# A change to a kernel

A Trainium2 kernel in raw Bass. Each change is traced through the code before it is run; then its result is given, and at the end why.

## The inputs

From the reference program:

~~~python
D_MODEL = 2048
BATCH = 1
SEQ = 256
DEPTH = 1
CHUNK = 64
NORM_EPS = 1e-6
RWKV_HEAD_DIM = 64
RWKV_HEADS = D_MODEL // RWKV_HEAD_DIM
RWKV_DECAY_LORA = 96
RWKV_AAA_LORA = 96
RWKV_GATE_LORA = 256
RWKV_GN_EPS = 64e-5
GDN_HEAD_DIM = 128
GDN_HEADS = D_MODEL // GDN_HEAD_DIM
GDN_CONV = 4
D_FF = -(-8 * D_MODEL // (3 * 256)) * 256
RWKV_SPLITS = (D_MODEL, D_MODEL, D_MODEL, RWKV_DECAY_LORA, RWKV_AAA_LORA, RWKV_GATE_LORA)
RWKV_COLS = sum(RWKV_SPLITS)
IN_SPLITS = (RWKV_COLS, 3 * D_MODEL, D_MODEL, GDN_HEADS, GDN_HEADS, D_MODEL, D_MODEL)
IN_COLS = sum(IN_SPLITS)
kernel_name = 'hybrid_rwkv7_gdn_sandwich_block'
_drawn_inputs = setup_inputs
def setup_inputs(seed: int = 0) -> dict:
    key = jax.random.key(seed)
    ks = jax.random.split(key, 26)
    L, D = DEPTH, D_MODEL
    nrm = lambda kk, shape, s: s * jax.random.normal(kk, shape, jnp.float32)
    gain = lambda kk, shape: 1.0 + nrm(kk, shape, 0.05)
    dt = jnp.exp(jax.random.uniform(ks[21], (L, GDN_HEADS), jnp.float32, math.log(1e-3), math.log(1e-1)))
    return {
        'x': nrm(ks[0], (BATCH, SEQ, D), 1.0),
        'norm_mix_pre': gain(ks[1], (L, D)),
        'norm_mix_post': gain(ks[2], (L, D)),
        'norm_ffn_pre': gain(ks[3], (L, D)),
        'norm_ffn_post': gain(ks[4], (L, D)),
        'w_in': nrm(ks[5], (L, D, IN_COLS), D ** -0.5),
        'rwkv_mix': jax.random.uniform(ks[6], (L, RWKV_COLS), jnp.float32),
        'rwkv_w0': jnp.linspace(-5.0, 1.0, D, dtype=jnp.float32)[None, :] + nrm(ks[7], (L, D), 0.1),
        'rwkv_w2': nrm(ks[8], (L, RWKV_DECAY_LORA, D), 0.1 * RWKV_DECAY_LORA ** -0.5),
        'rwkv_a0': nrm(ks[9], (L, D), 0.1),
        'rwkv_a2': nrm(ks[10], (L, RWKV_AAA_LORA, D), 0.1 * RWKV_AAA_LORA ** -0.5),
        'rwkv_g2': nrm(ks[11], (L, RWKV_GATE_LORA, D), RWKV_GATE_LORA ** -0.5),
        'rwkv_k_k': 0.85 + nrm(ks[12], (L, D), 0.05),
        'rwkv_k_a': gain(ks[13], (L, D)),
        'rwkv_r_k': nrm(ks[14], (L, RWKV_HEADS, RWKV_HEAD_DIM), 0.1),
        'rwkv_ln_w': gain(ks[15], (L, D)),
        'rwkv_ln_b': nrm(ks[16], (L, D), 0.02),
        'gdn_conv_w': nrm(ks[17], (L, GDN_CONV, 3 * D), GDN_CONV ** -0.5),
        'gdn_a_log': jnp.log(jax.random.uniform(ks[18], (L, GDN_HEADS), jnp.float32, 1.0, 16.0)),
        'gdn_dt_bias': dt + jnp.log(-jnp.expm1(-dt)),
        'gdn_norm_w': gain(ks[19], (L, GDN_HEAD_DIM)),
        'w_out': nrm(ks[20], (L, D, D), D ** -0.5),
        'ffn_w_gate': nrm(ks[22], (L, D, D_FF), D ** -0.5),
        'ffn_w_up': nrm(ks[23], (L, D, D_FF), D ** -0.5),
        'ffn_w_down': nrm(ks[24], (L, D_FF, D), D_FF ** -0.5),
    }
def setup_inputs(seed=0):
    import zlib
    import numpy as np
    out = dict(_drawn_inputs(seed))
    spreads = {}
    factors = {'rwkv_w2': 8.0, 'rwkv_k_k': 4.411, 'rwkv_ln_b': 5.102}
    for name, (base, spread) in spreads.items():
        noise = np.random.default_rng([zlib.crc32(name.encode()), seed]).standard_normal(out[name].shape)
        drawn = base * np.exp(spread * noise) if base else spread * noise
        out[name] = jnp.asarray(drawn.astype(out[name].dtype))
    for name, factor in factors.items():
        out[name] = (out[name] * factor).astype(out[name].dtype)
    return out
~~~

## The kernel

This version passes the check below. Parts that the changes do not touch are left out, as marked.

~~~python
from contextlib import ExitStack
import math
import numpy as np
import concourse.bass as bass
from concourse import mybir
F32 = mybir.dt.float32
F32R = mybir.dt.float32r
I32 = mybir.dt.int32
ALU = mybir.AluOpType
ACT = mybir.ActivationFunctionType
AX = mybir.AxisListType
P = 128
D = 2048
T = 256
NT = T // P
KC = D // P
NU = D // P
CH = 64
RH = 64
BK = 32
# ... lines 21 to 32 left out
PW = 384
# ... lines 34 to 60 left out
    def after(self, name, unit=0, lag=0):
        return unit * self.n + (self.names.index(name) + 1 - lag * self.n)
    def step(self, name, ins):
        ins.then_inc(self.sem, self.at(name))
# ... lines 65 to 68 left out
    def step(ins):
        name = next(names)
        done.step(name, ins)
        dve.wait_ge(done.sem, done.after(name, unit, lag))
# ... lines 73 to 83 left out
    def after(name):
        dve.wait_ge(done.sem, done.after(name))
# ... lines 86 to 102 left out
def build(nc, a, out):
    with ExitStack() as ctx:
# ... lines 105 to 108 left out
        ps = ctx.enter_context(nc.psum_tensor("ps", [P, 8, 512], F32))
        xh = sb("xh", [P, KC, T], F32R)
        xl = sb("xl", [P, KC, T], F32R)
        ident = sb("ident", [P, P])
# ... lines 113 to 116 left out
        stage = sb("stage", [P, 3 * 8 * PW])
        hi_all = sb("hi_all", [P, QBUF * 2 * PW], F32R)
        lo_all = sb("lo_all", [P, QBUF * 2 * PW], F32R)
# ... lines 120 to 129 left out
        tiles = sem("tiles")
# ... lines 131 to 143 left out
        raw = [stage[:, 8 * PW * i:8 * PW * (i + 1)].rearrange("p (k n) -> p k n", k=8) for i in range(3)]
        pu = mb("pu", [P, NT, 3 * PW])
        hi, lo = ([x[:, 2 * PW * i:2 * PW * (i + 1)].rearrange("p (k n) -> p k n", k=2) for i in range(QBUF)]
# ... lines 147 to 156 left out
        lev = mb("lev", [P, 4, BK])
        lev64 = mb("lev64", [P, CH])
        eye = mb("eye", [P, BK])
# ... lines 160 to 174 left out
        def load_unit_weights(sp, u, parts=range(6)):
            for i in parts:
# ... lines 177 to 179 left out
                for seg, col in enumerate(columns(j, u)):
# ... lines 181 to 215 left out
        def project(pe, u, q):
            j = q // 8
            pe.wait_ge(lo_ready, count(u, q + 1))
            for t in range(NT):
                if q % 8 == 0 and u + j > 0:
                    pe.wait_ge(pass_out, taken(3 * u + j - 1, t))
                for k in range(2):
                    last = product(ps[:, 6 + t, 0:PW], 2 * (q % 8) + k, t, hi[q % QBUF][:, k, :], lo[q % QBUF][:, k, :])
# ... lines 224 to 231 left out
        def take_out(act, u, j):
            for t in range(NT):
# ... lines 234 to 237 left out
                nc.scalar.activation(pu[:, t, (j % 3) * PW:(j % 3 + 1) * PW], ps[:, 6 + t, 0:PW], ACT.Copy,
                                     scale=rx[:, t:t + 1]).then_inc(pass_out, 1)
# ... lines 240 to 298 left out
        def out_pe(pe, n, bank, kc0, first, emptied=None, tell=False):
# ... lines 300 to 314 left out
        def out_part_pe(pe, n):
# ... lines 316 to 318 left out
            if g == 0 and p == 5:
                wait(pe, AB, "o3", NU - 1)
# ... lines 321 to 377 left out
        pre_act = Steps(sem("pre_act"), ["first", "hi0"] + [f"{x}{g + i}" for g in range(7) for i, x in enumerate(("sq", "hi"))] + ["sq7"]
                        + ["un0", "un1", "un2", "un3", "tlw", "tla", "tlg", "beta", "alog", "exp", "ln"])
        pre_pe = Steps(sem("pre_pe"), ["n1"] + [f"x{g}" for g in range(6)] + ["par", "x6", "x7", "lora"])
        XAT = (0, 256, 512, 1024, 1536, 2048)
        def transpose_x_pe(pe, done, src, read_out, groups=G8, bank=0):
            for g in groups:
                if g >= 4:
                    pe.wait_ge(read_out.sem, read_out.after(f"lo{g - 4}"))
                for k in range(2):
                    for t in range(NT):
                        last = nc.tensor.transpose(ps[:, bank + g % 4, k * T + t * P:k * T + (t + 1) * P],
                                                   src[:, t, (2 * g + k) * P:(2 * g + k + 1) * P], ident[:])
                done.step(f"x{g}", last)
        def transpose_x_act(act, done, turned, weight, groups=G8, bank=0):
            for g in groups:
                act.wait_ge(turned.sem, turned.after(f"x{g}"))
                for k in range(2):
                    kc = 2 * g + k
                    last = nc.scalar.activation(xh[:, kc, :], ps[:, bank + g % 4, k * T:(k + 1) * T], ACT.Copy,
                                                scale=par[:, weight, kc:kc + 1])
# ... lines 398 to 457 left out
        def load_gate(eng, u):
            g2 = a["rwkv_g2"][0].rearrange("(k p) n -> p k n", p=P)
            eng.dma_start(g2s[:], g2[:, :, bass.ds(u * P, P)]).then_inc(gate_in, 16)
# ... lines 461 to 466 left out
        with ExitStack() as c1:
# ... lines 468 to 486 left out
            def rows(v):
                return v.rearrange("(u p) -> u p", p=P)
            mix = a["rwkv_mix"][0]
            with nc.Block() as block:
                @block.sync
                def _(sp):
# ... lines 493 to 495 left out
                    def load_rows():
                        sp.dma_start(prow[1][96:112, :], rows(a["norm_mix_pre"][0])).then_inc(rows_in, 16)
                        sp.dma_start(prow[1][112:128, :], rows(a["norm_ffn_pre"][0])).then_inc(rows_in, 16)
                        for i in range(2):
                            sp.dma_start(prow[1][48 * i:48 * i + 48, :], rows(conv[i])).then_inc(rows_in, 16)
                            sp.dma_start(prow[2][48 * i:48 * i + 48, :], rows(conv[2 + i])).then_inc(rows_in, 16)
                        for i, v in enumerate(vecs):
                            sp.dma_start(prow[0][16 * i:16 * i + 16, :], rows(v)).then_inc(rows_in, 16)
                    def load_small():
                        with nc.allow_non_contiguous_dma(reason="a few hundred single values"):
                            for i, (c0, n) in enumerate(lora_cols):
# ... lines 507 to 513 left out
                        load_gate(sp, 0)
# ... lines 515 to 543 left out
                def _(pool):
# ... lines 545 to 555 left out
                    chain(nc.gpsimd.memset(ident[:], 0.0))
                    keep(ident[:], [[-1, P]], 0, 1, ALU.not_equal, 1.0)
# ... lines 558 to 565 left out
                    def fold(dst, tile):
                        chain(nc.gpsimd.tensor_tensor(dst, tile[:, 0:BK], tile[:, BK:2 * BK], ALU.add))
                        for q in (2, 3):
                            chain(nc.gpsimd.tensor_tensor(dst, dst, tile[:, BK * q:BK * q + BK], ALU.add))
# ... lines 570 to 581 left out
                    fold(eye[:], ident)
# ... lines 583 to 595 left out
                def _(act):
                    A, D_, Pe = pre_act, pre_dve, pre_pe
                    act.dma_start(nrow, rows(a["norm_mix_pre"][0])).then_inc(norm_in, 16)
# ... lines 599 to 620 left out
                    for t in range(NT):
                        act.wait_ge(D_.sem, D_.after(f"rxz2{t}"))
                        nc.scalar.activation(lp[:, t, :], ps[:, 4 + t, 0:LW], ACT.Copy, scale=rx[:, t:t + 1]
# ... lines 624 to 626 left out
                    act.wait_ge(Pe.sem, Pe.after("lora"))
                    act.wait_ge(D_.sem, D_.after("lomm3"))
                    for i, (_, n) in enumerate(lora_cols):
                        A.step(f"un{i}", nc.scalar.activation(
                            lf[0:n, i, :], ps[0:n, i // 2, (i % 2) * T:(i % 2 + 1) * T], ACT.Copy,
                            scale=lomm[0:n, i:i + 1]))
# ... lines 633 to 635 left out
                    A.step("tlw", nc.scalar.activation(tlw[:], lf[0:LORA_W, 0, :], ACT.Tanh))
                    A.step("tla", nc.scalar.activation(tla[:], lf[0:LORA_A, 1, :], ACT.Copy))
                    split_hi(act, 0, 6)
                    A.step("tlg", nc.scalar.activation(tlg[:], lf[:, 2:4, :], ACT.Tanh, scale=0.5))
                    act.wait_ge(pass_out, 2)
                    A.step("beta", nc.scalar.activation(bg[:, :, 0, :], lp[:, :, 448:464], ACT.Tanh, scale=0.5))
# ... lines 642 to 655 left out
                def _(dve):
                    A, D_, Pe = pre_act, pre_dve, pre_pe
                    def step(name, ins):
                        D_.step(name, ins)
                        dve.wait_ge(D_.sem, D_.after(name))
# ... lines 661 to 676 left out
                    step("sum", nc.vector.tensor_reduce(ss[:], ssc[:], AX.X, ALU.add))
# ... lines 678 to 682 left out
                    for i, (_, n) in enumerate(lora_cols):
# ... lines 684 to 688 left out
                    for i, (_, n) in enumerate(lora_cols):
# ... lines 690 to 714 left out
                def _(pe):
                    A, D_, Pe = pre_act, pre_dve, pre_pe
                    def warm(n):
                        for _ in range(n):
                            nc.tensor.transpose(ps[:, 6, 0:P], ident[:], ident[:])
# ... lines 720 to 722 left out
                    Pe.step("n1", nc.tensor.transpose(ps[:, 7, 3 * P:3 * P + KC], nrow, ident[0:KC, 0:KC]))
# ... lines 724 to 730 left out
                    for g in G8:
# ... lines 732 to 738 left out
                        if g == 4:
                            pe.wait_ge(D_.sem, D_.after("n1"))
                            pe.wait_ge(rows_in, 16 * N_ROWS)
                            for i, nr in enumerate((P, P, 96)):
                                last = nc.tensor.transpose(ps[:, 7, P * i:P * i + nr], prow[i][0:nr, :], ident[0:nr, 0:nr])
# ... lines 744 to 748 left out
                    for i, (c0, n) in enumerate(lora_cols):
                        for t in range(NT):
                            last = nc.tensor.transpose(
                                ps[0:n, i // 2, (i % 2) * T + t * P:(i % 2) * T + (t + 1) * P],
                                lp[:, t, c0:c0 + n], ident[:])
                    Pe.step("lora", last)
# ... lines 755 to 758 left out
        with ExitStack() as c2:
# ... lines 760 to 765 left out
            thg = th[:].rearrange("p (t c) -> p t c", t=NT)
            def rows_of(at, n):
                return early[:, at * T:(at + n) * T] if n == 1 else early[:, at * T:(at + n) * T].rearrange("p (a b) -> p a b", a=n)
            rkv, qkv, sq = rows_of(0, 3), rows_of(3, 3), rows_of(6, 3)
            sig, cum, wex, winv, al, kk, kmod = (rows_of(9 + i, 1) for i in range(7))
            prod, winc, ar, bhk, kn, egr = (rows_of(16, 1), rows_of(17, 1), rows_of(18, 2), rows_of(20, 2),
# ... lines 772 to 779 left out
            ege = tb("ege", [P, NT, 2])
# ... lines 781 to 790 left out
            bt = late_rows(4, 2).rearrange("p (h c j) -> p h c j", h=2, c=T // CH)
            tr = late_rows(6, 3).rearrange("p (c a j) -> p c a j", c=6, a=2)
            sl = late_rows(9, 4).rearrange("p (c h a j) -> p c h a j", c=T // CH, h=2, a=2)
            sv = late_rows(13, 2).rearrange("p (c h j) -> p c h j", c=T // CH, h=2)
            uv = late_rows(15, 2).rearrange("p (c h j) -> p c h j", c=T // CH, h=2)
            es = tb("es", [P, 6, 2 * BK])
            x64 = tb("x64", [P, 6, CH])
            xs64 = tb("xs64", [P, 6, CH])
            xi = tb("xi", [P, 6, BK])
            xs = tb("xs", [P, 6, BK])
            xt_ = tb("xit", [P, 6, CH])
            yw = tb("yw", [P, 6, BK])
            rhs = tb("rhs", [P, CH])
            rhg = tb("rhg", [P, P])
            vn = tb("vn", [P, P])
            stw = tb("stw", [P, CH])
            sg = tb("sg", [P, P])
            yy = tb("yy", [P, NT, P])
            oo = tb("oo", [P, NT, P])
            ga = tb("ga", [P, NT, P])
            gb = tb("gb", [P, NT, P])
            bv = tb("bv", [P, NT, P])
            ym = tb("ym", [P, 4])
            stt = tb("stt", [P, 6])
            rs = tb("rs", [P, 6])
            rst = tb("rst", [P, 6])
            LEVEL = (0, 4, 8, 16, 48)
            LV = range(5)
            clear = (sv, xt_)
# ... lines 820 to 830 stand in the diff
                         + rsqrt_names("n") + ["rq", "rkx", "gcc", "dt0", "dt1", "kk", "kn", "qn",
                                               "aw", "kh", "nege", "wlast", "glast", "kb", "ap", "rr", "bh", "qde",
                                               "tb0", "tb1", "g", "m0", "xs", "hs", "h", "tk0", "tk1"]
                         + [n for i in range(4) for n in (f"x{i}", f"m{i}_", f"a{i}")] + ["x4", "a4"]
                         + ["ga", "gz", "gb"])
            pool_names = ["up", "ub", "uh", "dm0", "dm1", "uv0", "uv1", "bv", "bvb"]
            pe_back = ([f"{x}{c}" for c in CN for x in ("r", "S", "u", "vn", "st", "sg", "y", "o")
                        if not (x == "S" and c == 0) and not (x in ("st", "sg") and c == 3)] + ["gate", "mT"])
            act_back = ([f"{x}{c}" for c in CN for x in ("r", "wa", "wb", "ua", "ub", "ya", "yb", "o")
                         if not (x in ("wa", "wb") and c in (0, 3))] + ["ysq", "osq", "mT"])
            dve_back = ([f"{x}{c}" for c in CN for x in ("g", "vn", "sa", "sb", "sg")
                         if not (x == "g" and c == 0) and not (x in ("sa", "sb", "sg") and c == 3)]
                        + ["ys", "nm", "yc", "yv", "ov", "st1", "st2"] + rsqrt_names("r")
                        + ["yn", "ylw", "ybv", "yg", "yga", "mix"])
            E, A, V, G = (Steps(m, names) for m, names in zip(front_sem, (pe_names, act_names, dve_names, pool_names)))
            EB, AB, VB, GB = (Steps(m, names) for m, names in
                              zip(back_sem, (pe_back, act_back, dve_back, ["on", "onw", "ogb"])))
            def wait(eng, steps, name, u, lag=0):
                eng.wait_ge(steps.sem, steps.after(name, u, lag))
            def cols(t):
                return slice(t * P, (t + 1) * P)
            def ccols(c):
                return slice(c * CH, (c + 1) * CH)
            def half(tile, m, odd):
                return tile.rearrange("p a (b e j) -> p a b e j", e=2, j=m)[:, :, :, odd, :]
            def half1(tile, m, odd):
                return tile.rearrange("p (b e j) -> p b e j", e=2, j=m)[:, :, odd, :]
            def mm(o, l, r, start=True, stop=True):
                return nc.tensor.matmul(o, l, r, start=start, stop=stop, skip_group_check=True)
            def chunk_pe(pe, u, lag, k, c):
                def after(steps, name):
                    wait(pe, steps, name, u, lag)
                t, b = c // 2, c % 2
                rb, ro = HALF[b], HALF[1 - b]
                if k == 1:
                    if c == 0:
                        after(A, "xf1")
# ... lines 868 to 871 left out
                    for h, hp in enumerate(HALF):
                        last = mm(ps[hp, 4, 0:CH], sl[:, c, h, 0, :], sv[:, c, h, :])
                    EB.step(f"r{c}", last)
                    if c > 0:
                        after(AB, f"o{c - 1}")
                        mm(ps[ro, 3, 0:P], gq[:, t, 2 if b else 1, :], sg[:], stop=False)
                        EB.step(f"S{c}", mm(ps[rb, 5, 0:P], gq[:, t, 3 if b else 0, :], sg[:]))
                elif k == 2:
# ... lines 880 to 882 left out
                    pe.sem_inc(tiles, 1)
                    for h, hp in enumerate(HALF):
                        last = mm(ps[hp, 4, CH:2 * CH], xt_[hp, c, :], rhs[hp, :])
                    EB.step(f"u{c}", last)
                    EB.step(f"vn{c}", mm(ps[rb, 5, P:2 * P], xt_[rb, 4 + t, :], rhg[rb, :] if c else vb[rb, 0, :]))
                else:
                    after(AB, f"ub{c}")
                    after(VB, f"vn{c}")
                    if c < 3:
                        for h, hp in enumerate(HALF):
                            last = mm(ps[hp, 4, 2 * CH:3 * CH], bt[:, h, c, :], uv[:, c, h, :])
                        EB.step(f"st{c}", last)
                    for h, hp in enumerate(HALF):
                        mm(ps[hp, 5, 4 * CH:5 * CH], sl[:, c, h, 1, :], sv[:, c, h, :], stop=False)
                    if c < 3:
                        for hp in HALF:
                            last = mm(ps[hp, 4, 3 * CH:5 * CH], kd[rb, t, hp], vn[rb, :])
                        EB.step(f"sg{c}", last)
                    for h, hp in enumerate(HALF):
                        last = mm(ps[hp, 5, 4 * CH:5 * CH], tr[hp, c, 1, :], uv[hp, c, h, :], start=False)
                    EB.step(f"y{c}", last)
                    EB.step(f"o{c}", mm(ps[ro, 3, 0:P], tr[rb, 4 + t, 1, :], vn[rb, :], start=c == 0))
            def gate_pe(pe, u, lag):
                pe.wait_ge(gate_in, 16 * u + (16 - 16 * lag))
                wait(pe, AB, "yb3", u, lag)
                for t in range(NT):
                    for k in range(2):
                        last = mm(ps[:, 5, T + t * P:T + (t + 1) * P], tlg[:, k, cols(t)], g2s[:, k, :], start=k == 0, stop=k == 1)
                EB.step("gate", last)
            def turn_pe(pe, u, lag):
                wait(pe, VB, "mix", u, lag)
                for t in range(NT):
                    last = nc.tensor.transpose(ps[:, 4, cols(t)], yy[:, t, :], ident[:])
                EB.step("mT", last)
            def mix_pe(pe, u, prev, more):
                q_at = [FIRST]
                after_p = (1, 2, 2, 2, 1, 1, 2)
                def fill(n):
                    for _ in range(n):
                        if more or q_at[0] < QU:
                            project(pe, u, q_at[0])
                        else:
                            out_part_pe(pe, q_at[0] - QU)
                        q_at[0] += 1
                def chunk(k, c):
                    if prev:
                        chunk_pe(pe, u, 1, k, c)
                def after(steps, name):
                    wait(pe, steps, name, u)
                pe.wait_ge(pass_out, taken(3 * u + 1, NT - 1))
                if prev:
                    wait(pe, V, "tk1", u, 1)
                for name, todo in (("tr1", ((1, 0, 2 * P), (1, T, PW + 2 * P))), ("tr2", ((0, 0, 0), (0, T, P))),
                                   ("tr3", ((2, 0, PW), (2, T, PW + P)))):
                    if name == "tr3":
                        chunk(1, 0)
                        if prev:
                            wait(pe, A, "xf1", u, 1)
                    for bank, at, col in todo:
                        for t in range(NT):
                            last = nc.tensor.transpose(ps[:, bank, at + t * P:at + (t + 1) * P],
                                                       pu[:, t, col:col + P], ident[:])
                    E.step(name, last)
# ... lines 946 to 951 left out
                E.step("lora", mm(ps[:, 0, T:2 * T], a2s[:], tla[:]))
# ... lines 953 to 960 left out
                chunk(1, 2)
                after(V, "c2v")
                after(G, "ub")
                for t in range(NT):
                    last = mm(ps[:, 1, cols(t)], ub[:, t, 1:2].to_broadcast([P, P]), cum_up)
                for k, m in enumerate((cum_up, strict_lo[:])):
                    for q in QUADS:
                        last = mm(ps[q, 1, T + 2 * k:T + 2 * k + 2], m[:, q], ub[:, :, 1])
                E.step("decay", last)
                after(V, "silu")
                after(A, "sqq")
                for t in range(NT):
                    for at, left, right in ((0, sq[:, 0, cols(t)], headsel), (2, sq[:, 1, cols(t)], ones),
                                            (3, sq[:, 2, cols(t)], ones), (4, prod[:, cols(t)], headsel)):
                        for q in QUADS:
                            last = mm(ps[q, 2, 8 * t + at:8 * t + at + right.shape[1]], left[:, q], right[:])
                E.step("norms", last)
                chunk(2, 2)
                fill(1)
                chunk(3, 2)
                after(V, "rkx")
                for t in range(NT):
                    nc.tensor.transpose(ps[:, 2, cols(t)], rn[:, t, 2:3].to_broadcast([P, P]), ident[:])
                    nc.tensor.transpose(ps[:, 2, T + t * P:T + (t + 1) * P], rn[:, t, 3:4].to_broadcast([P, P]), ident[:])
                    nc.tensor.transpose(ps[:, 0, cols(t)], rne[:, t, :], ident[:])
                    last = nc.tensor.transpose(ps[:, 0, T + t * P:T + (t + 1) * P],
                                               ub[:, t, 0:1].to_broadcast([P, P]), ident[:])
                E.step("rows", last)
# ... lines 989 to 997 stand in the diff
                    for h, hp in enumerate(HALF):
# ... lines 999 to 1029 stand in the diff
                    if i == 0:
                        after(A, "bt")
                    pe.sem_inc(tiles, 1)
                    for p in range(6):
                        for k, q in enumerate(QUADS):
                            if i == 0:
                                last = mm(ps[q, 2, CH * p:CH * p + BK], xs64[q, p, QUADS[k % 2]], tr[q, p, 0, QUADS[k % 2]])
# ... lines 1037 to 1042 stand in the diff
                for p in range(6):
                    for even, odd in (QUADS[0:2], QUADS[2:4]):
                        last = mm(ps[odd, 2, BK * p:BK * p + BK], tr[even, p, 0, QUADS[1]], xi[even, p, :])
                E.step("Y", last)
                if prev:
                    turn_pe(pe, u, 1)
                fill(after_p[5])
                after(A, "yw")
                pe.sem_inc(tiles, 1)
                for p in range(6):
                    for even, odd in (QUADS[0:2], QUADS[2:4]):
                        last = mm(ps[even, 2, T + BK * p:T + BK * p + BK], yw[odd, p, :], es[odd, p, BK:])
                E.step("X", last)
                fill(after_p[6])
                assert q_at[0] == FIRST + QU, q_at[0]
            LAST = ((1, 2, 1), (1, 2, 2), (1, 2, 1), (1, 2, 2))
            def finish_pe(pe, u):
                n_at = [FIRST]
                def fill(n):
                    for _ in range(n):
                        out_part_pe(pe, n_at[0])
                        n_at[0] += 1
                wait(pe, AB, "mT", u, 1)
                pe.wait_ge(mixed_lo, OG + 1)
                for c in CN:
                    for k in (1, 2, 3):
                        chunk_pe(pe, u, 0, k, c)
                        fill(LAST[c][k - 1])
                gate_pe(pe, u, 0)
# ... lines 1072 to 1077 left out
                for _ in range(WARM_OUT):
                    nc.tensor.transpose(ps[:, last_bank(2), 0:P], ident[:], ident[:])
            def chunk_act(act, u, lag, k, c, between=None):
                t, b = c // 2, c % 2
                rb, ro = HALF[b], HALF[1 - b]
                def fn(name, o, i, **kw):
                    AB.step(name, nc.scalar.activation(o, i, ACT.Copy, **kw))
                if k == 1:
                    wait(act, EB, f"r{c}", u, lag)
                    fn(f"r{c}", rhs[:], ps[:, 4, 0:CH])
                    if between:
                        between()
                    if c in (1, 2):
                        for h, hp in enumerate(HALF):
                            fn(f"w{'ab'[h]}{c}", stw[hp, :], sv[hp, c, h, :], scale=wlast[hp, c:c + 1])
                elif k == 2:
                    wait(act, EB, f"u{c}", u, lag)
                    for h, hp in enumerate(HALF):
                        fn(f"u{'ab'[h]}{c}", uv[hp, c, h, :], ps[hp, 4, CH:2 * CH], scale=-1.0)
                else:
                    wait(act, EB, f"y{c}", u, lag)
                    for h, hp in enumerate(HALF):
                        fn(f"y{'ab'[h]}{c}", yy[rb, t, hp], ps[hp, 5, 4 * CH:5 * CH])
                    wait(act, EB, f"o{c}", u, lag)
                    fn(f"o{c}", oo[rb, t, :], ps[ro, 3, 0:P])
            def squares_act(act, u, lag):
                wait(act, VB, "yc", u, lag)
                AB.step("ysq", nc.scalar.activation(sqo[:, 0, :], yy[:].rearrange("p a b -> p (a b)"), ACT.Square))
                wait(act, AB, "o3", u, lag)
                AB.step("osq", nc.scalar.activation(sqo[:, 1, :], oo[:].rearrange("p a b -> p (a b)"), ACT.Square))
            def turn_act(act, u, lag):
                wait(act, EB, "mT", u, lag)
# ... lines 1110 to 1115 left out
            def turn_dve(dve, u, lag):
                wait(dve, AB, "mT", u, lag)
                nc.vector.tensor_tensor(xl[:, u - lag, :], ps[:, 4, 0:T], xh[:, u - lag, :].bitcast(F32), ALU.subtract
                                        ).then_inc(mixed_lo, 1)
            def mix_act(act, u, prev, more):
                q_at = [FIRST + LEAD]
                if not more:
                    wait(act, AB, "mT", u - 2)
                def fill(n):
                    for _ in range(n):
                        if more or q_at[0] < QU:
                            split_hi(act, u, q_at[0])
                        else:
                            out_hi(act, q_at[0] - QU)
                        if not more and q_at[0] - (FIRST + LEAD) < OG:
                            mix_hi(act, q_at[0] - (FIRST + LEAD))
                        q_at[0] += 1
                def chunk(k, c):
                    if prev:
                        chunk_act(act, u, 1, k, c)
                def after(steps, name):
                    wait(act, steps, name, u)
                def fn(name, o, i, f=ACT.Copy, **kw):
                    A.step(name, nc.scalar.activation(o, i, f, **kw))
                fill(1)
                after(E, "tr1")
                after(G, "up")
                fn("uv", rkv[:, 2, :], ps[:, 1, 0:T], scale=up[:, OMM + 2:OMM + 3])
                fn("cv", qkv[:, 2, :], ps[:, 1, T:2 * T], scale=up[:, TAP[3] + 2:TAP[3] + 3])
                after(E, "tr2")
                for i, x in enumerate("rk"):
                    fn(f"u{x}", rkv[:, i, :], ps[:, 0, i * T:(i + 1) * T], scale=up[:, OMM + i:OMM + i + 1])
                chunk(1, 0)
                after(E, "tr3")
                for i, x in enumerate("qk"):
                    fn(f"c{x}", qkv[:, i, :], ps[:, 2, i * T:(i + 1) * T], scale=up[:, TAP[3] + i:TAP[3] + i + 1])
# ... lines 1152 to 1154 left out
                after(E, "lora")
                fn("tw", sig[:], ps[:, 0, 0:T], ACT.Tanh, scale=0.5, bias=up[:, HW0:HW0 + 1])
                fn("ta", al[:], ps[:, 0, T:2 * T], ACT.Tanh, scale=0.5, bias=up[:, HA0:HA0 + 1])
# ... lines 1158 to 1162 left out
                fn("sqk", sq[:, 0, :], kk[:], ACT.Square)
                after(V, "c2k")
                fn("tq", th[:].rearrange("p (a b) -> p a b", a=3), qkv[:], ACT.Tanh, scale=0.5)
                fill(2)
                chunk(2, 1)
                after(V, "cex")
                fn("wex", wex[:], wex[:], ACT.Exp, scale=-KAPPA)
                fn("winv", winv[:], cum[:], ACT.Exp, scale=KAPPA)
                fn("winc", winc[:], cum[:], ACT.Exp, scale=-KAPPA)
                fill(1)
                chunk(3, 1)
                after(V, "silu")
                fn("sqq", sq[:, 1:3, :], qkv[:, 0:2, :], ACT.Square)
                if prev:
                    chunk_act(act, u, 1, 1, 2, lambda: take_out(act, u, 2))
                else:
                    take_out(act, u, 2)
                chunk(2, 2)
                fill(2)
                chunk(3, 2)
                after(E, "decay")
                fn("egr", egr[:], ps[:, 1, 0:T], ACT.Exp)
                fn("ege", ege[:].rearrange("p t w -> p w t"), ps[:, 1, T:T + 4].rearrange("p (w t) -> p w t", w=2), ACT.Exp)
                fill(1)
                chunk(1, 3)
                after(V, "dt1")
                fn("edt", dd[:], dd[:], ACT.Exp)
                fill(1)
                chunk(2, 3)
                fill(1)
                chunk(3, 3)
                after(V, "rr")
# ... lines 1195 to 1203 stand in the diff
                for q in range(2):
                    for b in range(2):
                        fn(f"sv{q}{b}", sv[HALF[q], b:T // CH:2, 1 - q, :],
# ... lines 1207 to 1223 stand in the diff
                if more:
                    take_out(act, u, 3)
                fill(6)
                after(E, "Y")
                fn("yw", yw[:].rearrange("p a j -> p (a j)"), ps[:, 2, 0:6 * BK])
                if prev:
                    turn_act(act, u, 1)
                    load_lnw(act, u)
                fill(2)
                if more:
                    take_out(act, u, 4)
                after(V, "x4")
                for k, q in enumerate(QUADS):
                    fn(f"xd{k}", xt_[q, :, QUADS[k % 2]], es[q, :, BK:])
                after(E, "X")
                for b, even in enumerate(QUADS[0::2]):
                    fn(f"xf{b}", xt_[even, :, QUADS[1]], ps[even, 2, T:T + 6 * BK].rearrange("p (a j) -> p a j", a=6),
                       scale=-1.0)
                fill(1)
                if more:
                    after(G, "bvb")
                    load_lnb(act, u + 1)
                assert q_at[0] == FIRST + QU + LEAD, q_at[0]
            def finish_act(act, u):
                n_at = [FIRST + LEAD]
                def fill(n):
                    for _ in range(n):
                        out_hi(act, n_at[0])
                        n_at[0] += 1
# ... lines 1253 to 1276 left out
            def chunk_dve(dve, u, lag, k, c):
                t, b = c // 2, c % 2
                rb = HALF[b]
                def after(steps, name):
                    wait(dve, steps, name, u, lag)
                if k == 1:
                    if c > 0:
                        after(EB, f"S{c}")
                        stv_v(VB, f"g{c}", rhg[rb, :], ps[rb, 5, 0:P], nege[rb, t:t + 1], vb[rb, t, :])
                elif k == 2:
                    after(EB, f"vn{c}")
                    VB.step(f"vn{c}", nc.vector.tensor_copy(vn[rb, :], ps[rb, 5, P:2 * P]))
                elif c < 3:
                    after(EB, f"sg{c}")
                    if c > 0:
                        after(AB, f"wb{c}")
                    for h, hp in enumerate(HALF):
# ... lines 1294 to 1302 left out
            def output_dve(dve, u, lag, part):
                def after(steps, name):
                    wait(dve, steps, name, u, lag)
# ... lines 1306 to 1310 left out
                if part == 0:
                    after(AB, "yb3")
                    VB.step("ys", nc.vector.tensor_reduce(ym[:], y4, AX.X, ALU.add))
# ... lines 1314 to 1317 left out
                elif part == 1:
                    after(AB, "osq")
                    VB.step("yv", nc.vector.tensor_reduce(
                        stt[:, 0:4], sqo[:, 0, :].rearrange("p (a j) -> p a j", j=RH), AX.X, ALU.add))
                    VB.step("ov", nc.vector.tensor_reduce(
                        stt[:, 4:6], sqo[:, 1, :].rearrange("p (a j) -> p a j", j=P), AX.X, ALU.add))
# ... lines 1324 to 1332 left out
                elif part == 3:
# ... lines 1334 to 1339 left out
                    after(EB, "gate")
# ... lines 1341 to 1348 left out
            def mix_dve(dve, u, prev, more):
                q_at = [FIRST + LEAD]
                after_p = (2, 2, 2, 2, 1)
                def fill(n):
                    for _ in range(n):
                        if more or q_at[0] < QU:
                            split_lo(dve, u, q_at[0])
                        else:
                            out_lo(dve, q_at[0] - QU)
                        if not more and q_at[0] - (FIRST + LEAD) < OG:
                            mix_lo(dve, q_at[0] - (FIRST + LEAD))
                        q_at[0] += 1
                def chunk(k, c):
                    if prev:
                        chunk_dve(dve, u, 1, k, c)
                def output(part):
                    if prev:
                        output_dve(dve, u, 1, part)
                def after(steps, name):
                    wait(dve, steps, name, u)
# ... lines 1369 to 1376 left out
                def shift(i, x, bank, at):
                    stv(f"s{x}", rkv[:, i, 1:T], ps[:, bank, at:at + T - 1], up[:, MIX_R + i:MIX_R + i + 1], rkv[:, i, 1:T])
                def conv(j, i, x, bank, at):
# ... lines 1380 to 1382 left out
                    stv(f"c{j}{x}", qkv[:, i, d:T], ps[:, bank, at:at + T - d], up[:, TAP[j] + i:TAP[j] + i + 1], qkv[:, i, d:T])
# ... lines 1384 to 1394 left out
                ts("kx", kk[:], rkv[:, 1, :], up[:, K_K:K_K + 1], None, ALU.mult)
# ... lines 1396 to 1417 left out
                tt("kmod", kmod[:], kmod[:], rkv[:, 1, :])
                ts("rr0", prod[:], rkv[:, 0, :], up[:, R_K:R_K + 1], None, ALU.mult)
# ... lines 1420 to 1424 left out
                stv("silu", qkv[:], th[:].rearrange("p (a b) -> p a b", a=3), 1.0, qkv[:], ALU.add, ALU.mult)
                chunk(1, 2)
                fill(1)
                after(E, "norms")
# ... lines 1429 to 1439 left out
                after(A, "ege")
                V.step("gcc", nc.vector.tensor_copy(gcc[:], ps[:, 1, T:T + 2]))
                done("gcc")
                for t in range(NT):
                    ts(f"dt{t}", dd[:, t, :], ps[:, 1, cols(t)], gcc[:, t:t + 1], 0.0, ALU.subtract, ALU.min)
                chunk(1, 3)
                after(E, "rows")
                tt("kk", kk[:], kk[:], ps[:, 0, 0:T])
                tt("kn", kn[:], qkv[:, 1, :], ps[:, 2, T:2 * T])
                tt("qn", gq[:, :, 4:6, :], qkv[:, 0, :].rearrange("p (t b j) -> p t b j", t=NT, b=2),
# ... lines 1450 to 1455 left out
                if prev:
                    wait(dve, EB, "o3", u, 1)
                ts("nege", nege[:], ege[:, :, 0], -1.0, None, ALU.mult)
                ts("wlast", wlast[:], winc[:, CH - 1:T:CH], 1.0, None, ALU.mult)
                ts("glast", glast[:], egr[:, CH - 1:T:CH], 1.0, None, ALU.mult)
                done("kn")
                tt("kb", gq[:, :, 0:4:3, :], kn[:].rearrange("p (t b j) -> p t b j", t=NT, b=2),
# ... lines 1463 to 1465 left out
                tt("rr", ar[:, 1, :], rkv[:, 0, :], winc[:])
# ... lines 1467 to 1469 left out
                tt("qde", gq[:, :, 1:3, :], gq[:, :, 4:6, :], egr[:].rearrange("p (t b j) -> p t b j", t=NT, b=2))
                fill(2)
                def masked(name, to, h, rows):
                    tt(name, to, ps[rows, h, :].rearrange("p (c a j) -> p c a j", a=2, j=CH),
                       fold2[rows, :, :].unsqueeze(1).to_broadcast([CH, T // CH, 2, CH]))
                after(E, "in")
                for h, hp in enumerate(HALF):
                    masked(f"tb{h}", tr[hp, 0:4, :, :], h, hp)
                fill(1)
                after(E, "g")
                after(G, "dm1")
                tt("g", tr[:, 4:6, :, :], ps[:, 5, 0:T].rearrange("p (t a j) -> p t a j", t=NT, a=2), dm[:])
                done("g")
                tt("m0", x64[:], tr[:, :, 0, :], lev64[:].unsqueeze(1).to_broadcast([P, 6, CH]))
                done("m0")
                V.step("xs", nc.vector.transpose(xs64[:], x64[:]))
                tt("hs", xi[:], x64[:, :, 0:BK], x64[:, :, BK:], ALU.add)
                done("hs")
                tt("h", es[:, :, BK:], eye[:].unsqueeze(1).to_broadcast([P, 6, BK]), xi[:], ALU.subtract)
                after(A, "ah1")
# ... lines 1490 to 1492 left out
                for i in LV:
                    after(E, f"P{i}")
                    if i == 0:
                        after(A, "ec3")
                    cs = slice(LEVEL[i], BK if i == 0 else 2 * BK)
                    tt(f"x{i}", es[:, :, cs], es[:, :, cs], ps[:, 2, 0:6 * CH].rearrange("p (a j) -> p a j", a=6)[:, :, cs],
                       ALU.subtract)
                    done(f"x{i}")
                    if i < 4:
                        tt(f"m{i}_", xi[:], es[:, :, 0:BK], lev[:, i:i + 1, :].to_broadcast([P, 6, BK]))
                        done(f"m{i}_")
                        V.step(f"a{i}", nc.vector.transpose(xs[:], xi[:]))
                    else:
                        V.step("a4", nc.vector.transpose(xi[:], es[:, :, BK:]))
# ... lines 1507 to 1513 left out
                after(A, "gates")
                if prev:
                    wait(dve, VB, "mix", u, 1)
                ts("ga", ga[:], thg[:, :, P:2 * P], 0.5, 0.5, ALU.mult, ALU.add)
                stv("gz", gb[:], thg[:, :, 0:P], 1.0, pu[:, :, 2 * PW:2 * PW + P], ALU.add, ALU.mult)
                done("gz")
                stv("gb", gb[:], thg[:, :, 2 * P:3 * P], 1.0, gb[:], ALU.add, ALU.mult)
# ... lines 1521 to 1523 left out
                def fill(n):
                    for _ in range(n):
                        out_lo(dve, n_at[0])
                        n_at[0] += 1
# ... lines 1528 to 1547 left out
            def output_pool(pool, u, lag):
                wait(pool, VB, "r10", u, lag)
                tt_g(GB, "on", oo[:], oo[:], rs[:, 4:6].unsqueeze(2).to_broadcast([P, NT, P]))
                wait(pool, GB, "on", u, lag)
                tt_g(GB, "onw", oo[:], oo[:], gnw[:].unsqueeze(1).to_broadcast([P, NT, P]))
                wait(pool, GB, "onw", u, lag)
                tt_g(GB, "ogb", oo[:], oo[:], gb[:])
            def mix_pool(pool, u, prev):
                def after(steps, name):
                    wait(pool, steps, name, u)
                def tt(*x):
                    tt_g(G, *x)
                if prev:
                    wait(pool, V, "x3", u, 1)
# ... lines 1562 to 1568 left out
                after(A, "edt")
                for b, rb in enumerate(HALF):
# ... lines 1571 to 1574 left out
                after(A, "sv11")
                for q, hp in enumerate(HALF):
# ... lines 1577 to 1580 left out
                if prev:
                    output_pool(pool, u, 1)
                if prev:
                    wait(pool, VB, "ybv", u, 1)
# ... lines 1585 to 1591 left out
            def _(sp):
# ... lines 1593 to 1595 left out
                wait(sp, V, "h", NU - 1)
                wait(sp, E, "g", NU - 1)
                wait(sp, A, "kd1", NU - 1)
                sp.dma_start(x1, a["x"][0].rearrange("(t p) n -> p t n", p=P)).then_inc(x1_in, 16)
                sp.dma_start(row, a["norm_mix_post"][0].partition_broadcast(P)).then_inc(row_in, 16)
                for f, split in enumerate((OQ, OQ + 4, OQ + 4, OQ + OP)):
# ... lines 1602 to 1654 left out
        A = Steps(sem("ffn_act"), [f"hi{g}" for g in range(6)] + ["ss0", "ss1", "hi6", "hi7"])
        V = Steps(sem("ffn_dve"), ["sum", "var"] + root_names("p", NT)
                  + ["x0", "lo0", "x1", "x2", "lo1", "x3", "lo2", "x4", "lo3", "x5", "x6", "lo4", "x7", "lo5"]
                  + ["v2"] + root_names("q", NT) + ["half", "gate", "lo6", "lo7"]
                  + [f"w0{b}" for b in LAST_B] + ["sum0", "var0"] + root_names("r0_", 1)
                  + ["w12", "y01", "w13", "y00", "w11", "w10", "sum1", "var1"] + root_names("r1_", 1) + ["y11", "y10"])
        E = Steps(sem("ffn_pe"), [f"x{g}" for g in G8])
# ... lines 1662 to 1697 left out
        def _(act):
# ... lines 1699 to 1703 left out
            def high(g):
                transpose_x_act(act, A, E, NORM2, range(g, g + 1), 4)
# ... lines 1706 to 1710 left out
            def gate_tanh():
                for t in range(NT):
                    last = nc.scalar.activation(tg_[:, t, :], ps[:, t, :], ACT.Tanh, scale=half_rs[:, t:t + 1])
# ... lines 1714 to 1743 left out
            def down_act(j, s, n, landed, order=range(NB)):
# ... lines 1745 to 1750 left out
                for i, b in enumerate(order):
# ... lines 1752 to 1767 left out
            for t in range(NT):
                for i, b in enumerate(LAST_B):
# ... lines 1770 to 1775 left out
        def _(dve):
# ... lines 1777 to 1792 left out
            def second_norm():
# ... lines 1794 to 1799 left out
                V.step("gate", nc.vector.tensor_tensor(gate_rs[:], half_rs[:], rr[:], ALU.mult))
                done("gate")
# ... lines 1802 to 1804 left out
            def first_dve():
# ... lines 1806 to 1808 left out
                V.step("sum", nc.vector.tensor_reduce(ssx[:], ssy[:], AX.X, ALU.add))
# ... lines 1810 to 1849 left out
            def down_dve(j, s, n, order=range(NB)):
                left(j, s)
                for i, b in enumerate(order):
# ... lines 1853 to 1863 left out
            for i, b in enumerate(LAST_B):
# ... lines 1865 to 1874 left out
            for t in range(NT):
# ... lines 1876 to 1880 left out
                V.step(f"sum{t}", nc.vector.tensor_reduce(ssx[:, one], ssy[:, t, 0:NB], AX.X, ALU.add))
# ... lines 1882 to 1888 left out
        def _(pe):
            def turn(jb):
                pe.wait_ge(hidden_done, jb + 1)
                for k in range(4):
                    for t in range(NT):
                        c0 = (k % 2) * T + t * P
                        last = nc.tensor.transpose(ps[:, 4 + k // 2, c0:c0 + P], hid[:, t, k * P:(k + 1) * P],
                                                   ident[:])
                last.then_inc(turned, 1)
            def turn_x(g):
                pe.wait_ge(V.sem, V.after(f"x{g}"))
                transpose_x_pe(pe, E, x2, V, range(g, g + 1), 4)
            def first_pe():
                turn_x(0)
                for _ in range(WARM_FFN):
                    nc.tensor.transpose(ps[:, 7, 0:P], ident[:], ident[:])
# ... lines 1905 to 1926 left out
            def down_pe(j, s, n, first, order=range(NB)):
                pe.wait_ge(left_lo, j + 1)
                for i, b in enumerate(order):
# ... lines 1930 to 1944 left out
            for t in range(NT):
                for i, b in enumerate(LAST_B):
# ... lines 1947 to 1965 left out
~~~

## The check

Each version is built for the chip and then run in the instruction-level simulator with its race detector on. The run must end, and the outputs must be finite and agree with the reference within bounds. A version can fail by a data race, a semaphore race, a deadlock, NaN or inf, wrong values, a read of memory that it has not written, or a refusal by the build. The simulator fills memory that was never written with NaN and refuses most reads of bytes that still belong to an earlier tile.

## Change 1, to the kernel above

~~~diff
--- before.py
+++ after.py
@@ -820,11 +820,11 @@
             QUADS = [slice(BK * q, BK * q + BK) for q in range(P // BK)]
             HALF = [slice(CH * h, CH * h + CH) for h in range(2)]
             CN = range(T // CH)
-            pe_names = (["tr1", "tr2", "tr3", "lora", "decay", "norms", "rows", "in", "bt", "tok", "g", "kn"]
-                        + [f"P{i}" for i in LV] + ["Y", "X"])
+            pe_names = (["tr1", "tr2", "tr3", "lora", "decay", "norms", "rows", "in", "tok", "bt", "g", "P0", "kn"]
+                        + [f"P{i}" for i in LV[1:]] + ["Y", "X"])
             act_names = ["uv", "cv", "ur", "uk", "cq", "ck", "tw", "ta", "sqk", "tq", "wex", "winv", "winc",
-                         "sqq", "egr", "ege", "edt", "ah0", "ah1", "bt", "v", "sv00", "sv01", "sv10", "sv11",
-                         "vb0", "vb1", "kd0", "kd1", "gates", "ec0", "ec1", "ec2", "ec3", "yw", "xd0", "xd1", "xd2", "xd3", "xf0", "xf1"]
+                         "sqq", "egr", "ege", "edt", "ah0", "ah1", "v", "sv00", "sv01", "sv10", "sv11",
+                         "vb0", "vb1", "bt", "ec0", "ec1", "ec2", "ec3", "gates", "kd0", "kd1", "yw", "xd0", "xd1", "xd2", "xd3", "xf0", "xf1"]
             dve_names = (["sv"] + [f"c{j}v" for j in range(3)] + ["sr", "sk", "kx"]
                          + [f"c{j}{x}" for j in range(3) for x in "qk"]
                          + ["sig", "al", "cum", "cex", "kf", "kmod", "rr0", "pr", "silu", "nrm", "bon"]
@@ -989,9 +989,8 @@
                 chunk(1, 3)
                 fill(1)
                 chunk(2, 3)
-                fill(1)
+                fill(2)
                 chunk(3, 3)
-                fill(1)
                 after(V, "bh")
                 pe.sem_inc(tiles, 1)
                 for c in CN:
@@ -999,31 +998,27 @@
                         for j in range(2):
                             last = mm(ps[HALF[h ^ j], h, c * P:(c + 1) * P], bhk[hp, j, ccols(c)], ar[hp, :, ccols(c)])
                 E.step("in", last)
+                for t in range(NT):
+                    nc.tensor.transpose(ps[:, 4, cols(t)], rkv[:, 2, cols(t)], ident[:])
+                    last = nc.tensor.transpose(ps[:, 4, T + t * P:T + (t + 1) * P], qkv[:, 2, cols(t)], ident[:])
+                E.step("tok", last)
+                fill(1)
                 if prev:
                     wait(pe, AB, "o3", u, 1)
-                    pe.sem_inc(tiles, 1)
+                pe.sem_inc(tiles, 1)
                 for c in CN:
                     for h, hp in enumerate(HALF):
                         for j in range(2):
                             last = mm(ps[HALF[h ^ j], 2 + h, ccols(c)], bhk[hp, j, ccols(c)], ident[hp, hp])
                 E.step("bt", last)
-                for t in range(NT):
-                    nc.tensor.transpose(ps[:, 4, cols(t)], rkv[:, 2, cols(t)], ident[:])
-                    last = nc.tensor.transpose(ps[:, 4, T + t * P:T + (t + 1) * P], qkv[:, 2, cols(t)], ident[:])
-                E.step("tok", last)
-                fill(1)
-                if prev:
-                    gate_pe(pe, u, 1)
                 after(V, "qde")
                 for c in CN:
                     b = c % 2
                     last = mm(ps[HALF[b], 5, (c // 2) * P:(c // 2 + 1) * P], kn[:, ccols(c)],
                               gq[:, c // 2, 3:6:2, :] if b else gq[:, c // 2, 0:5:4, :])
                 E.step("g", last)
-                after(A, "bt")
-                for t in range(NT):
-                    last = nc.tensor.transpose(ps[:, 3, T + t * P:T + (t + 1) * P], kn[:, cols(t)], ident[:])
-                E.step("kn", last)
+                if prev:
+                    gate_pe(pe, u, 1)
                 fill(2)
                 for i in LV:
                     after(V, f"a{i - 1}" if i else "xs")
@@ -1037,6 +1032,10 @@
                             else:
                                 last = mm(ps[q, 2, CH * p + LEVEL[i]:CH * p + CH], xs[q, p, :], es[q, p, LEVEL[i]:])
                     E.step(f"P{i}", last)
+                    if i == 0:
+                        for t in range(NT):
+                            last = nc.tensor.transpose(ps[:, 3, T + t * P:T + (t + 1) * P], kn[:, cols(t)], ident[:])
+                        E.step("kn", last)
                     fill(after_p[i])
                 after(V, "a4")
                 pe.sem_inc(tiles, 1)
@@ -1195,9 +1194,7 @@
                 for h, hp in enumerate(HALF):
                     fn(f"ah{h}", sl[hp, :, h, :, :].rearrange("p c a j -> p a c j"),
                        ar[hp, :, :].rearrange("p a (c j) -> p a c j", j=CH))
-                after(E, "bt")
-                fn("bt", bt[:].rearrange("p h c j -> p h (c j)"), ps[:, 2:4, 0:T])
-                fill(2)
+                fill(1)
                 after(E, "tok")
                 after(G, "uh")
                 fn("v", vt[:].rearrange("p a b -> p (a b)"), ps[:, 4, 0:T])
@@ -1207,17 +1204,20 @@
                            ps[HALF[b], 4, 0:T].rearrange("p (t h j) -> p t h j", t=NT, h=2)[:, :, 1 - q, :])
                 for t in range(NT):
                     fn(f"vb{t}", vb[:, t, :], ps[:, 4, T + t * P:T + (t + 1) * P], scale=uh[:, t:t + 1])
+                after(E, "bt")
+                fn("bt", bt[:].rearrange("p h c j -> p h (c j)"), ps[:, 2:4, 0:T])
+                fill(1)
+                after(V, "g")
+                for k, q in enumerate(QUADS):
+                    fn(f"ec{k}", es[q, :, 0:BK], tr[q, :, 0, QUADS[k % 2]])
+                fn("gates", thg, pu[:, :, 2 * PW:3 * PW], ACT.Tanh, scale=0.5)
+                if prev:
+                    wait(act, EB, "gate", u, 1)
+                    load_gate(act, u)
+                fill(1)
                 after(E, "kn")
                 for t in range(NT):
                     fn(f"kd{t}", kd[:, t, :], ps[:, 3, T + t * P:T + (t + 1) * P], scale=ege[:, t, 1:2])
-                fn("gates", thg, pu[:, :, 2 * PW:3 * PW], ACT.Tanh, scale=0.5)
-                after(V, "g")
-                for k, q in enumerate(QUADS):
-                    fn(f"ec{k}", es[q, :, 0:BK], tr[q, :, 0, QUADS[k % 2]])
-                if prev:
-                    wait(act, EB, "gate", u, 1)
-                    load_gate(act, u)
-                fill(1)
                 if prev:
                     squares_act(act, u, 1)
                 fill(1)
~~~

### Trace

1. The diff, hunk by hunk.
   - Names: `pe_names` becomes in, tok, bt, g, P0, kn, P1...; `act_names` becomes ah1, v, sv*, vb*, bt, ec*, gates, kd*, yw.
   - PE before "in": `fill(1)` before `chunk(3, 3)` becomes `fill(2)`, and the one after it goes.
   - PE middle: "tok" (bank 4) moves before "bt" (banks 2, 3) and before the o3 wait. `pe.sem_inc(tiles, 1)` becomes unconditional. `gate_pe` (bank 5, columns T:2T) moves from before "g" to after it. `after(A, "bt")` goes.
   - PE, P loop: "kn" (bank 3, columns T:2T) follows P0.
   - ACT: v/sv/vb come first, then bt, ec, gates, the gate wait with `load_gate`, and kd last. Fills are redistributed.

2. Do names and code agree? PE issues in, tok, bt, g, P0, kn, P1..P4, Y, X, and the list has the same order. `gate_pe` steps EB, where "gate" still falls after o3 and before mT. ACT issues ah0, ah1, v, sv00..sv11, vb0, vb1, bt, ec0..ec3, gates, kd0, kd1, yw, as listed. Every wait by name therefore resolves to its own instruction.

3. "tok" now precedes `wait(pe, AB, "o3", u, 1)`. Could it overwrite live bank 4 data? Bank 4 in chunk 3 holds r3 (0:CH) and u3 (CH:2CH). `chunk_pe` with k=3 opens with `after(AB, f"ub{c}")`, and ub3 follows r3 and ua3 on ACT, so ACT has read both. The o3 value is in bank 3 and is not touched. The DVE reads for chunk 2 (`sg2`) are covered or not at lines 868 to 871, which are left out; the moved line follows the same chunk calls either way.

4. ACT writes sv and vb sooner. Chunk 3 of the previous unit reads sv on PE in y3. ACT's `after(E, "tok")` comes after y3 in PE program order, and the Trainium skill's TensorE page has matmuls complete in program order. ACT also waited for y3 and o3 in its own `chunk(3, 3)`. That overwrite is ordered.

5. "bt" writes banks 2 and 3. Bank 2 held "rows", read by DVE in kn and qn; `after(V, "bh")` is later in `dve_names` than both. Bank 3 held o3, and the AB wait still stands before bt. ACT reads both banks in `fn("bt", ...)`. P0 writes bank 2 behind `if i == 0: after(A, "bt")`.

6. "kn" lost its own `after(A, "bt")`. PE executed that wait just before P0 and kn follows P0, so the wait still covers the bank 3 write. While DVE reads bank 2 for x0, kn writes bank 3: different banks. ACT reads bank 3 for kd after `E.kn`, while P1 writes bank 2. The next unit's chunks touch bank 3 after `wait(pe, A, "xf1", u, 1)`, which is past kd1.

7. ec writes `es[q, :, 0:BK]` after V "g". It reads tr, written by tb0, tb1 and g, all at or before "g". DVE's "h" writes columns BK: only. DVE reads the ec columns in x0 after `after(A, "ec3")`. The last PE reader of es was X of the unit before, for which ACT waited before xf0. `gates` rewrites the storage of th after V "g", later than silu, th's earlier reader. `load_gate` still waits for EB "gate" before replacing g2s. These close.

8. Bank 5 is next. After the change PE runs:
   - `after(V, "qde")`, then four matmuls into `ps[HALF[b], 5, (c // 2) * P:...]`, columns 0:256, ending in `E.step("g", last)`;
   - then `if prev: gate_pe(pe, u, 1)`, writing `ps[:, 5, T + t * P:T + (t + 1) * P]`, columns 256:512, on all four quadrants.
   
   DVE runs `after(E, "g")`, `after(G, "dm1")`, then `tt("g", tr[:, 4:6, :, :], ps[:, 5, 0:T]..., dm[:])`, which reads bank 5 on all 128 partitions.

9. Does anything hold the gate matmuls until that read is over? `gate_pe` has two waits. For u=1, lag=1, `pe.wait_ge(gate_in, 16)` is met by the preload `load_gate(sp, 0)`; a middle unit needs 16u, from the previous unit's load. `wait(pe, AB, "yb3", u, 1)` was already met, since o3 is later than yb3 on ACT and PE waited for o3 before bt. Neither mentions V "g". The first PE wait on DVE after g is `after(V, "xs")` in P0, which stands behind the gate and `fill(2)`.

10. Conversely, does DVE wait for the gate before reading g? Its waits are E "g" and G "dm1". E "g" is raised by the last g matmul, before any gate matmul. EB "gate" is waited for only in output part 3, much later. Nothing orders the PE writes of bank 5 and the DVE read in either direction.

11. The byte ranges are disjoint: 0:256 against 256:512 fp32 columns. Does that save it? The skill's PSUM page says two engines on one bank and quadrant at the same time collide even at disjoint columns, with an error and wrong data for the reader. In the earlier order gate came before g, so DVE's wait for E "g" covered all PE writes of bank 5. Elsewhere the code serialises by bank: `after(A, "ege")` stands before DVE's gcc read of bank 1, and y waits for `VB vn{c}` in bank 5 at other columns.

12. Timing gives no escape. Four K=128, N=128 gate matmuls are issued directly behind g, and the DVE read starts on g's completion. If dm1 is ready early, which is likely as it depends on edt, they overlap. This recurs for every unit with prev.

13. Fills: PE had 1, 1, 1, 2 around this block and now has 2, 1, 2: both 5, so the final assert holds. ACT had 2, 1 and now has 1, 1, 1: both 3. One PE fill now precedes chunk(3, 3), while DVE waits for EB "o3" before nege. Whether the needed lo piece comes earlier depends on LEAD and on fills at lines left out. ACT's later wait for the gate forms no visible cycle, since the gate needs only yb3 and a load already issued.

14. `tiles` rises once more for the first unit. No printed line waits on it. Operand shapes, engines and memories are unchanged, so no legality question arises.

15. Weighing: slots, names and the moved waits close. The deadlock idea rests on unseen fill placement. The bank 5 conflict rests wholly on printed lines: gate writes on PE against the DVE read of g, unordered, first met at u=1. The forecast is a PSUM bank conflict reported as a data race.

Verdict before the run: it fails with a data race (chance of passing: 10 in 100).

### Result

The version failed with a data race.

~~~text
PsumBankConflict: PSUM bank conflict (core 0): DVE READ(ps) and the earlier PE WRITE(ps) both use PSUM bank 5, partitions 0-31, and nothing orders them: the earlier instruction is PE instruction #1216 and engine DVE is only synchronized with PE instructions through #1212.
Prior Instruction I-10681 :  PE Matmult out=[dt.float32@ps_set+2944:[[4096, 128], [1, 128]]] in=[dt.float32@g2s_set+128:[[256, 128], [1, 128]], dt.float32@tlg_set+384:[[512, 128], [1, 128]]] start_tensor_calc=False stop_tensor_calc=True tile_size=(128, 128) tile_position=(0, 0)  update:S[pe_back]++1
Current Instruction I-5666 : DVE TensorTensor wait:S[pool_front]>=14 out=[dt.float32@late_set+2048:[[4352, 128], [1, 256]]] in=[dt.float32@ps_set+2560:[[4096, 128], [1, 256]], dt.float32@late_set:[[4352, 128], [1, 256]]] op=AluOpType.mult  update:S[dve_front]++1
~~~

## Trying a fix

Steps 8 to 12 found it: PE #1216 is the last gate matmul into bank 5, DVE's "g" multiply reads that bank, and its wait covers PE only through #1212. The gate must follow V "g"; after P0 the existing V "xs" wait supplies that.

~~~diff
--- before.py
+++ after.py
@@ -1018,6 +1018,4 @@
                               gq[:, c // 2, 3:6:2, :] if b else gq[:, c // 2, 0:5:4, :])
                 E.step("g", last)
-                if prev:
-                    gate_pe(pe, u, 1)
                 fill(2)
                 for i in LV:
@@ -1037,4 +1035,6 @@
                             last = nc.tensor.transpose(ps[:, 3, T + t * P:T + (t + 1) * P], kn[:, cols(t)], ident[:])
                         E.step("kn", last)
+                        if prev:
+                            gate_pe(pe, u, 1)
                     fill(after_p[i])
                 after(V, "a4")
~~~

P0 waits for V "xs", which follows "g", so the bank 5 read is over before the gate writes. EB order and fill totals stay. The new risk is a cycle: ACT waits for the gate before load_gate, while PE runs fill(2) first. Counting fills back from the end, ACT has made those pieces already; DVE's osq wait needed kn anyway. Left-out fills and a hidden second bank conflict remain, but a pass is likely. Chance of passing: 80 in 100.

The patched version passed the check.

The run confirms that this order passes; it was not run on a chip. The patch cures the fault with no added wait: V "xs" holds the gate back until DVE has read bank 5. "The gate must follow V "g"" is too strong, since either order would do if enforced. It gives up an earlier gate, so ACT's `load_gate` also stands behind P0. The fill count in the forecast holds for any `LEAD` that is not negative, but it covers ACT only: `project` waits for `lo_ready`, and DVE's fills are partly left out.

## Why change 1 failed

The deciding rule is the PSUM page's of the Trainium skill: two engines in one bank and quadrant must be ordered, even at disjoint columns. Before the change the gate stood before "g", and PE matmuls complete in program order, so DVE's wait for E "g" covered the gate writes too. By that page a chip is harmed when the accesses overlap: `PSUM_COLLISION` and wrong data for the reader.

The trace in hindsight. The forecast was right. Steps 8 to 11 decided it, and they hold.

Step 9 is too strong in "The first PE wait on DVE after g is `after(V, "xs")`": `fill(2)` comes sooner and `project` waits for `lo_ready`, likely raised by DVE's `split_lo` (body left out). It still stands behind the gate matmuls of the failing version.

Step 13's "One PE fill now precedes chunk(3, 3)" miscounts: `fill(2)` stands there, one more than before. Its totals of 5 and 3 recount correctly. Its "the gate needs only yb3 and a load already issued" is too narrow: on the PE queue the gate also stands behind the waits for o3 and for V "qde".

Step 12's early dm1 is a guess. Steps 3, 13 and 14 rested partly on left-out lines. The patched version keeps the moved "tok", the fills and the unconditional `tiles` increment, so those doubts are settled for the simulator.

To carry over. When a block of matmuls moves past a semaphore step on the PE queue, list every read or write by another engine in the PSUM bank and quadrants that the block writes, and check that each is ordered before or after the block's matmuls, even where columns are disjoint.
